# A change to a kernel

A Trainium2 kernel in Tile for eight cores. Each change is traced through the code before it is run; then its result is given, and at the end why.

## The reference

~~~python
import jax, jax.numpy as jnp
from jax import lax
import numpy as np
D_MODEL = 2048
BATCH = 1
SEQ = 256
DEPTH = 2
N_MIXERS = 2
BLOCK = 128
NEG_INF = -1e30
RMS_EPS = 1e-6
FOX_HEAD_DIM = 64
FOX_HEADS = D_MODEL // FOX_HEAD_DIM
FOX_WIDTH = FOX_HEADS * FOX_HEAD_DIM
FOX_IN = 4 * FOX_WIDTH + FOX_HEADS
SWA_HEAD_DIM = 64
SWA_Q_HEADS = D_MODEL // SWA_HEAD_DIM
SWA_KV_HEADS = SWA_Q_HEADS // 8
SWA_GROUP = SWA_Q_HEADS // SWA_KV_HEADS
SWA_WINDOW = 128
SWA_WIDTH = SWA_Q_HEADS * SWA_HEAD_DIM
SWA_KV_WIDTH = SWA_KV_HEADS * SWA_HEAD_DIM
SWA_IN = 2 * SWA_WIDTH + 2 * SWA_KV_WIDTH
ROPE_THETA = 500000.0
ROT_DIM = SWA_HEAD_DIM // 4
N_FOX_LAYERS = (DEPTH + 1) // 2
N_SWA_LAYERS = DEPTH // 2
kernel_name = "fox_swa_sink_interleaved_gated_hybrid"
def rmsnorm(x, g):
    x32 = x.astype(jnp.float32)
    y = x32 * lax.rsqrt(jnp.mean(x32 * x32, axis=-1, keepdims=True) + RMS_EPS)
    return (y * g.astype(jnp.float32)).astype(x.dtype)
def partial_rope(x, pos):
    half = ROT_DIM // 2
    inv_freq = ROPE_THETA ** (-jnp.arange(half, dtype=jnp.float32) / half)
    ang = pos[:, None] * inv_freq[None, :]
    cos = jnp.cos(ang)[None, :, None, :]
    sin = jnp.sin(ang)[None, :, None, :]
    x32 = x.astype(jnp.float32)
    x1, x2 = x32[..., :half], x32[..., half:ROT_DIM]
    rot = jnp.concatenate([x1 * cos - x2 * sin, x2 * cos + x1 * sin], axis=-1)
    return jnp.concatenate([rot.astype(x.dtype), x[..., ROT_DIM:]], axis=-1)
def fox_attention(q, k, v, log_f):
    B, S, H, d = q.shape
    nb = S // BLOCK
    scale = d ** -0.5
    c = jnp.cumsum(log_f, axis=1).transpose(0, 2, 1)
    kf = k.astype(jnp.float32)
    key_pos = jnp.arange(S)
    qb = q.reshape(B, nb, BLOCK, H, d).transpose(1, 0, 2, 3, 4)
    cb = c.reshape(B, H, nb, BLOCK).transpose(2, 0, 1, 3)
    def one_block(args):
        qi, ci, i = args
        s = jnp.einsum('bqhd,bkhd->bhqk', qi.astype(jnp.float32), kf) * scale
        s = s + ci[..., None] - c[:, :, None, :]
        qpos = i * BLOCK + jnp.arange(BLOCK)
        mask = key_pos[None, :] <= qpos[:, None]
        s = jnp.where(mask[None, None], s, NEG_INF)
        p = jax.nn.softmax(s, axis=-1).astype(v.dtype)
        return jnp.einsum('bhqk,bkhd->bqhd', p, v)
    out = lax.map(one_block, (qb, cb, jnp.arange(nb)))
    return out.transpose(1, 0, 2, 3, 4).reshape(B, S, H * d)
def swa_attention(q, k, v, sinks):
    B, S = q.shape[:2]
    nb = S // BLOCK
    scale = SWA_HEAD_DIM ** -0.5
    qb = q.reshape(B, nb, BLOCK, SWA_KV_HEADS, SWA_GROUP, SWA_HEAD_DIM)
    def band(t):
        tp = jnp.pad(t, ((0, 0), (BLOCK, 0), (0, 0), (0, 0)))
        tp = tp.reshape(B, nb + 1, BLOCK, SWA_KV_HEADS, SWA_HEAD_DIM)
        return jnp.concatenate([tp[:, :-1], tp[:, 1:]], axis=2)
    kw, vw = band(k), band(v)
    s = jnp.einsum('bnqhgd,bnkhd->bnhgqk', qb.astype(jnp.float32), kw.astype(jnp.float32)) * scale
    t_loc = jnp.arange(BLOCK)[:, None]
    j_loc = jnp.arange(2 * BLOCK)[None, :]
    diff = t_loc + BLOCK - j_loc
    key_abs = (jnp.arange(nb)[:, None, None] - 1) * BLOCK + j_loc[None]
    mask = (diff >= 0)[None] & (diff < SWA_WINDOW)[None] & (key_abs >= 0)
    s = jnp.where(mask[None, :, None, None], s, NEG_INF)
    sink = sinks.astype(jnp.float32).reshape(SWA_KV_HEADS, SWA_GROUP)[None, None, :, :, None, None]
    m = jnp.maximum(jnp.max(s, axis=-1, keepdims=True), sink)
    e = jnp.exp(s - m)
    denom = jnp.sum(e, axis=-1, keepdims=True) + jnp.exp(sink - m)
    p = (e / denom).astype(v.dtype)
    o = jnp.einsum('bnhgqk,bnkhd->bnqhgd', p, vw)
    return o.reshape(B, S, SWA_WIDTH)
def setup_float32(seed: int = 0) -> dict:
    key = jax.random.key(0)
    ks = jax.random.split(key, 10)
    x = jax.random.normal(ks[0], (BATCH, SEQ, D_MODEL), jnp.float32)
    norm_g = 1.0 + 0.02 * jax.random.normal(ks[1], (DEPTH, D_MODEL), jnp.float32)
    fox_w_in = jax.random.normal(ks[2], (N_FOX_LAYERS, D_MODEL, FOX_IN), jnp.float32) * D_MODEL ** -0.5
    fox_b_f = (jnp.linspace(1.0, 6.0, FOX_HEADS, dtype=jnp.float32)[None, :]
               + 0.1 * jax.random.normal(ks[3], (N_FOX_LAYERS, FOX_HEADS), jnp.float32))
    fox_w_out = jax.random.normal(ks[4], (N_FOX_LAYERS, FOX_WIDTH, D_MODEL), jnp.float32) * FOX_WIDTH ** -0.5
    swa_w_in = jax.random.normal(ks[5], (N_SWA_LAYERS, D_MODEL, SWA_IN), jnp.float32) * D_MODEL ** -0.5
    swa_sinks = 0.5 * jax.random.normal(ks[6], (N_SWA_LAYERS, SWA_Q_HEADS), jnp.float32)
    swa_w_out = jax.random.normal(ks[7], (N_SWA_LAYERS, SWA_WIDTH, D_MODEL), jnp.float32) * SWA_WIDTH ** -0.5
    final_g = 1.0 + 0.02 * jax.random.normal(ks[8], (D_MODEL,), jnp.float32)
    return {"x": x, "norm_g": norm_g, "fox_w_in": fox_w_in, "fox_b_f": fox_b_f,
            "fox_w_out": fox_w_out, "swa_w_in": swa_w_in, "swa_sinks": swa_sinks,
            "swa_w_out": swa_w_out, "final_g": final_g}
def reference_float32(x, norm_g, fox_w_in, fox_b_f, fox_w_out, swa_w_in, swa_sinks, swa_w_out, final_g):
    B, S, _ = x.shape
    pos = jnp.arange(S, dtype=jnp.float32)
    for i in range(DEPTH):
        h = rmsnorm(x, norm_g[i])
        j = i // N_MIXERS
        if i % N_MIXERS == 0:
            p = h @ fox_w_in[j]
            W = FOX_WIDTH
            q = p[..., :W].reshape(B, S, FOX_HEADS, FOX_HEAD_DIM)
            k = p[..., W:2 * W].reshape(B, S, FOX_HEADS, FOX_HEAD_DIM)
            v = p[..., 2 * W:3 * W].reshape(B, S, FOX_HEADS, FOX_HEAD_DIM)
            gate = p[..., 3 * W:4 * W]
            log_f = jax.nn.log_sigmoid(p[..., 4 * W:].astype(jnp.float32) + fox_b_f[j].astype(jnp.float32))
            y = fox_attention(q, k, v, log_f)
            w_out = fox_w_out[j]
        else:
            p = h @ swa_w_in[j]
            WQ, WK = SWA_WIDTH, SWA_KV_WIDTH
            q = p[..., :WQ].reshape(B, S, SWA_Q_HEADS, SWA_HEAD_DIM)
            k = p[..., WQ:WQ + WK].reshape(B, S, SWA_KV_HEADS, SWA_HEAD_DIM)
            v = p[..., WQ + WK:WQ + 2 * WK].reshape(B, S, SWA_KV_HEADS, SWA_HEAD_DIM)
            gate = p[..., WQ + 2 * WK:]
            q = partial_rope(q, pos)
            k = partial_rope(k, pos)
            y = swa_attention(q, k, v, swa_sinks[j])
            w_out = swa_w_out[j]
        y = y * jax.nn.silu(gate)
        x = x + y @ w_out
    return rmsnorm(x, final_g)
_drawn_inputs = setup_float32
def setup_float32(seed=0):
    import zlib
    import numpy as np
    out = dict(_drawn_inputs(seed))
    spreads = {}
    factors = {'norm_g': 6.62, 'swa_sinks': 60.662, 'final_g': 8.166}
    for name, (base, spread) in spreads.items():
        noise = np.random.default_rng([zlib.crc32(name.encode()), seed]).standard_normal(out[name].shape)
        drawn = base * np.exp(spread * noise) if base else spread * noise
        out[name] = __import__('jax').numpy.asarray(drawn.astype(out[name].dtype))
    for name, factor in factors.items():
        out[name] = (out[name] * factor).astype(out[name].dtype)
    return out
def setup_inputs():
    return {k: jnp.asarray(v).astype(jnp.bfloat16) for k, v in setup_float32(0).items()}
def reference(**inputs):
    out = reference_float32(**{k: v.astype(jnp.float32) for k, v in inputs.items()})
    return jax.tree.map(lambda v: v.astype(jnp.bfloat16), out)
~~~

## The kernel

This version passes the check below. Parts that the changes do not touch are left out, as marked.

~~~python
import numpy as np
from concourse import mybir, bass
import concourse.tile as tile
BF = mybir.dt.bfloat16
F16 = mybir.dt.float16
F32 = mybir.dt.float32
AF = mybir.ActivationFunctionType
ALU = mybir.AluOpType
AX = mybir.AxisListType
NEG = -1e30
EPS = 1e-6
CS = 16.0
ALL8 = ("core_a", "core_b", "hbm")
def input_shard_spec():
    return {
        "fox_w_out": (None, None, ALL8),
        "swa_w_out": (None, None, ALL8),
        "final_g": (ALL8,),
        "x": (None, None, ALL8),
        "norm_g": (None, ALL8),
        "fox_b_f": (None, ALL8),
        "swa_sinks": (None, ALL8),
    }
# ... lines 24 to 35 left out
def kernel(tc, ins, outs):
# ... lines 37 to 45 left out
    DVE, ACT, POOL, PE = nc.vector, nc.scalar, nc.gpsimd, nc.tensor
    SYNC = mybir.DependencyInfo(mybir.DependencyClass.Sync, mybir.DependencyReason.DATA)
    from contextlib import ExitStack
    with ExitStack() as es:
        P = es.enter_context(tc.sbuf_pool(name="sb", bufs=1))
        PS = es.enter_context(tc.psum_pool(name="ps", bufs=8))
        def sb(shape, dt, name):
            return P.tile(shape, dt, name=name)
        def ps(shape, dt, name):
            return PS.tile(shape, dt, name=name, tag="bank")
        SY, SC = nc.sync, nc.scalar
        es.enter_context(tc.manual_schedule(engines=None))
        x_o = sb([128, 2, 256], BF, "x_o")
        ident = sb([128, 128], BF, "ident")
        gc = sb([128, 4], BF, "gc")
        wfo = sb([128, 2, 32], BF, "wfo")
        bf_b = sb([128, 4], BF, "bf_b")
# ... lines 63 to 65 left out
        SY.dma_start(out=x_o[:], in_=x_d.rearrange("(b p) c -> p b c", p=128))
        SC.dma_start(out=gc[:, 0:2], in_=ins["norm_g"][0].rearrange("(m p) -> p m", p=128))
        SC.dma_start(out=bf_b[:], in_=ins["fox_b_f"][0].partition_broadcast(128))
        ACT.preload_act_table_set("natural_log_exp_and_others")
        wqk = sb([128, 2, 8, 2, 256], BF, "wqk")
        wv = sb([128, 2, 8, 256], BF, "wv")
        wg = sb([128, 2, 8, 256], BF, "wg")
        wo1 = sb([128, 2, 8, 256], BF, "wo1")
# ... lines 74 to 76 left out
        def rows(w):
            return w.rearrange("(r m p) c -> p m r c", p=128, m=2)
        wq_v = rows(wi1[:, bass.ds(pid * 256, 256)])
        wk_v = rows(wi1[:, bass.ds(pid * 256 + 2048, 256)])
        wv_v = rows(wi1[:, bass.ds(pid * 256 + 4096, 256)])
        wg_v = rows(wi1[:, bass.ds(pid * 256 + 6144, 256)])
# ... lines 83 to 86 left out
        g2_v = rows(wi2[:, bass.ds(pid * 256 + 2560, 256)])
        wo1_v, wo2_v = rows(wo1_d), rows(wo2_d)
        quarters = [(m, slice(4 * j, 4 * j + 4)) for m in range(2) for j in range(2)]
        queue = []
        def load(out, in_, behind=None):
            d = SY.dma_start(out=out, in_=in_)
            queue.append(d)
            if behind is None and len(queue) > 4:
                behind = queue[-5]
            if behind is not None:
                tc.add_manual_dep(d.ins, behind.ins.name, SYNC)
        m, s = quarters[0]
        load(wqk[:, m, s, 0, :], wq_v[:, m, s, :])
        SY.dma_start(out=wfo[:], in_=wi1[bass.ds(pid * 256, 256), 8192:8224].rearrange("(m p) c -> p m c", p=128))
        load(wqk[:, m, s, 1, :], wk_v[:, m, s, :])
        wz = sb([128, 256], BF, "wz")
        DVE.memset(wz[:], 0.0)
        mask_c, mask_w, tri_b = (sb([128, 128], BF, n) for n in ("mask_c", "mask_w", "tri_b"))
        cosA, sinA = sb([128, 2, 5, 16], F32, "cosA"), sb([128, 2, 5, 16], F32, "sinA")
        mask2 = mask_c[:].unsqueeze(1).to_broadcast([128, 2, 128])
        mc4 = sb([128, 4, 129], BF, "mc4")
        mw4 = sb([128, 4, 128], BF, "mw4")
        kP = sb([128, 4, 256], F16, "kP")
        vP = sb([128, 2, 4, 128], F16, "vP")
        qP = sb([128, 4, 256], F16, "qP")
        CT = sb([128, 2, 128], F16, "CT")
        sum_row = [(1 - h % 2) * 64 + (h // 2) * 32 for h in range(4)]
        k2P = sb([128, 2, 256], F16, "k2P")
        v2P = [sb([128, 4, 64], F16, f"v2P{b}") for b in range(2)]
        mhalf = sb([128, 2], F32, "mhalf")
        ones_b = sb([128, 1], BF, "ones_b")
        ones_w = sb([128, 128], BF, "ones_w")
        ones_s = sb([128, 128], BF, "ones_s")
        ch = sb([128, 128], F16, "ch")
# ... lines 121 to 131 left out
        pall = [sb([128, 8, 1], F32, f"pall_{b}") for b in range(2)]
        fall = [sb([128, 8, 256], BF, f"fall_{b}") for b in range(2)]
        cols2 = [((0, 128), (128, 128)), ((0, 128), (128, 64), (192, 64))]
        sall = [sb([128, 8, len(cols2[b])], F32, f"sall_{b}") for b in range(2)]
        xT = [sb([128, 8, 256], F16, f"xT_{m}") for m in range(2)]
        fxa = sb([128, 8, 10], F32, "fxa")
        uall = [sb([128, 8, 64], F16, f"uall_{b}") for b in range(2)]
        dests = [*uall, *xT, fxa, *yall1[0], *yall1[1], *xall[0], *xall[1], *yall2[0], *yall2[1]]
        cc = es.enter_context(tc.collective(replica_groups=[list(range(8))], shared_outs=[d[:] for d in dests + pall + sall + fall], sems=len(dests) + 5))
        sem_of = {id(d): cc.sems[i] for i, d in enumerate(dests)}
        sem_out = [cc.sems[len(dests):len(dests) + 2], cc.sems[len(dests) + 2:len(dests) + 5]]
        def send(s, ap, src, **pattern):
            return cc.remote_dma_broadcast_einops(ap, src, remote_sem=s, **(pattern or {"repeat": "R p f -> S p R f"}))
        def gather(dst, src, **pattern):
            s = sem_of[id(dst)]
            cc.wait_inc(s, send(s, dst[:], src, **pattern), acquire=[dst[:]])
        def row_diags(r, n, name):
            hi, lo = sb([128, n], BF, name + "_hi"), sb([128, n], F32, name + "_lo")
            dg = sb([128, n, 2, 128], BF, name + "_dg")
            DVE.tensor_copy(hi[:], r)
            DVE.tensor_tensor(out=lo[:], in0=r, in1=hi[:], op=ALU.subtract)
            hf = sb([128, n], F32, name + "_hf")
            DVE.tensor_copy(hf[:], hi[:])
            for b in range(n):
                for i, c in enumerate((hf, lo)):
                    DVE.tensor_scalar(out=dg[:, b, i, :], in0=ident[:], scalar1=c[:, b:b + 1], scalar2=None, op0=ALU.mult)
            return dg
        def row_mm(dst, dg):
            n = dg.shape[1]
            for b in range(n):
                for i in range(2):
                    PE.matmul(dst[:, b * 128:(b + 1) * 128], lhsT=ones_w[:], rhs=dg[:, b, i, :], start=(b == 0 and i == 0), stop=(b == n - 1 and i == 1))
        warm_ps = ps([128, 256], F32, "warm_ps")
        def warm(n):
            for _ in range(n):
                PE.matmul(warm_ps[:], lhsT=wz[:, 0:128], rhs=wz[:], start=True, stop=True)
        def select(out, in_, op, sign, fill):
            POOL.affine_select(out=out[:], in_=in_, compare_op=op, fill=fill, base=0, pattern=[[-sign, 128]], channel_multiplier=sign)
        select(ident, wz[:, 0:128], ALU.not_equal, 1, 1.0)
        select(tri_b, ones_s[:], ALU.is_ge, -1, 0.0)
        select(mask_c, wz[:, 0:128], ALU.is_ge, 1, NEG)
        POOL.memset(ones_b[:], 1.0)
        POOL.memset(cmul[:, 0:1], 1.0 / 2048)
        POOL.memset(cmul[:, 1:2], 64.0 / 2048)
        POOL.memset(cadd[:, 0:1], EPS)
        POOL.memset(cadd[:, 1:2], 64.0 * EPS)
        warm(10)
        gT = sb([128, 4], F32, "gT")
        DVE.tensor_copy(gT[:, 0:2], gc[:, 0:2])
        xTo = sb([128, 2, 256], F16, "xTo")
        for m in range(2):
            pt = ps([128, 256], BF, "xtp")
            for b in range(2):
                PE.transpose(pt[:, b * 128:(b + 1) * 128], x_o[:, b, m * 128:(m + 1) * 128], ident[:])
            DVE.tensor_scalar(out=xTo[:, m, :], in0=pt[:], scalar1=gT[:, m:m + 1], scalar2=None, op0=ALU.mult)
            if m == 0:
                gather(xT[m], xTo[:, m, :])
        warm(5)
        fps = ps([128, 2, 32], F32, "fps")
        for b in range(2):
            for m in range(2):
                PE.matmul(fps[:, b, :], lhsT=xTo[:, m, b * 128:(b + 1) * 128], rhs=wfo[:, m, :], start=m == 0, stop=m == 1)
        fmsg = sb([128, 8, 2, 5], F32, "fmsg")
        ssq = sb([128, 2], F32, "ssq")
        sqj = [sb([128, 256], F32, f"sqj{b}") for b in range(2)]
        for b in range(2):
            sq_done = DVE.scalar_tensor_tensor(out=sqj[b][:], in0=x_o[:, b, :], scalar=1.0, in1=x_o[:, b, :], op0=ALU.mult, op1=ALU.mult, accum_out=ssq[:, b:b + 1])
        DVE.tensor_copy(fmsg[:, :, :, 4], ssq[:].unsqueeze(1).to_broadcast([128, 8, 2]))
        DVE.tensor_copy(fmsg[:, :, :, 0:4], fps[:].rearrange("p b (s h) -> p s b h", s=8))
        gather(fxa, fmsg[:].rearrange("p s b c -> p s (b c)"), rearrange="R P S F -> S P R F")
        POOL.tensor_copy(ch[:], ident[:])
        warm(4)
        qps = ps([128, 2, 256], F32, "qps")
        kps = ps([128, 2, 256], F32, "kps")
        def qk_proj(m, rs, between=None):
            for qk, dst in ((0, qps), (1, kps)):
                if qk == 1 and between is not None:
                    between()
                for r in rs:
                    for c in range(2):
                        PE.matmul(dst[:, c, :], lhsT=wqk[:, m, r, qk, c * 128:(c + 1) * 128], rhs=xT[m][:, r, :],
                                  start=(m == 0 and r == 0 and c == 0), stop=(m == 1 and r == 7 and c == 1))
        fx = sb([128, 2, 5], F32, "fx")
        fx_done = DVE.tensor_reduce(out=fx[:].rearrange("p b c -> p (b c)"), in_=fxa[:].rearrange("p r c -> p c r"), axis=AX.X, op=ALU.add)
        m, s = quarters[1]
        load(wqk[:, m, s, 0, :], wq_v[:, m, s, :], sq_done)
        load(wqk[:, m, s, 1, :], wk_v[:, m, s, :])
        for m, s in quarters[2:]:
            load(wqk[:, m, s, 0, :], wq_v[:, m, s, :])
            load(wqk[:, m, s, 1, :], wk_v[:, m, s, :], fx_done if s.start == 0 else None)
        SY.dma_start(out=gc[:, 2:4], in_=ins["norm_g"][1].rearrange("(m p) -> p m", p=128))
        SY.dma_start(out=sk_b[:], in_=ins["swa_sinks"][0].partition_broadcast(128))
        for w_t, view in ((wv, wv_v), (wg, wg_v), (wo1, wo1_v)):
            for m, s in quarters:
                load(w_t[:, m, s, :], view[:, m, s, :])
        w2_parts = [lambda m, behind=None, j=j: load(w2[:, m, 4 * j:4 * j + 4, 0:256], q2_v[:, m, 4 * j:4 * j + 4, :], behind) for j in range(2)]
        w2_parts.append(lambda m, behind=None: load(w2[:, m, :, 256:320], u2_v[:, m, :, :], behind))
        for part in w2_parts:
            part(0)
        SY.dma_start(out=cf[:], in_=cf_d[:, :])
        SY.dma_start(out=cu[:], in_=cu_d[bass.ds(odd * 128, 128), :])
        xg_done = []
        ms = sb([128, 2], F32, "ms")
        rstd = sb([128, 2], F32, "rstd")
        DVE.tensor_scalar(out=ms[:], in0=fx[:, :, 4], scalar1=1.0 / 2048, scalar2=EPS, op0=ALU.mult, op1=ALU.add)
        POOL.tensor_tensor(out=rstd[:], in0=ms[:], in1=mhalf[:], op=ALU.pow)
        gather(xT[1], xTo[:, 1, :])
        POOL.memset(qP[:], 0.0)
        for h, r0 in enumerate(sum_row):
            POOL.memset(qP[r0:r0 + 3, h, :], -CS)
        select(mask_w, wz[:, 0:128], ALU.is_gt, -1, NEG)
        z = sb([128, 2, 4], F32, "z")
        for b in range(2):
            DVE.scalar_tensor_tensor(out=z[:, b, :], in0=fx[:, b, 0:4], scalar=rstd[:, b:b + 1], in1=bf_b[:], op0=ALU.mult, op1=ALU.add)
        az = sb([128, 2, 4], F32, "az")
        DVE.scalar_tensor_tensor(out=az[:], in0=z[:], scalar=-1.0, in1=z[:], op0=ALU.mult, op1=ALU.min)
        ez = sb([128, 2, 4], F32, "ez")
        ACT.activation(out=ez[:], in_=az[:], func=AF.Exp)
        lz = sb([128, 2, 4], F32, "lz")
        ACT.activation(out=lz[:], in_=ez[:], func=AF.Ln, bias=1.0)
        ACT.preload_act_table_set("exp_and_others")
        dg1 = row_diags(rstd[:], 2, "r1")
        LF = sb([128, 2, 3, 4], BF, "LF")
        lf, lr = sb([128, 2, 4], F32, "lf"), sb([128, 2, 4], F32, "lr")
        DVE.scalar_tensor_tensor(out=lf[:], in0=z[:], scalar=0.0, in1=lz[:], op0=ALU.min, op1=ALU.subtract)
        DVE.tensor_copy(LF[:, :, 0, :], lf[:])
        DVE.tensor_tensor(out=lr[:], in0=lf[:], in1=LF[:, :, 0, :], op=ALU.subtract)
        DVE.tensor_copy(LF[:, :, 1, :], lr[:])
        DVE.tensor_tensor(out=LF[:, :, 2, :], in0=lr[:], in1=LF[:, :, 1, :], op=ALU.subtract)
        lfb = [LF[:, b].rearrange("p i h -> p (i h)") for b in range(2)]
        cps = ps([128, 2, 12], F32, "cps")
        rps = ps([128, 256], F32, "rps")
        rbc = sb([128, 256], F32, "rbc")
        cs, rem = sb([128, 2, 4], F32, "cs"), sb([128, 2, 4], F32, "rem")
        def sums():
            PE.matmul(cps[:, 0, :], lhsT=tri_b[:], rhs=lfb[0], start=True, stop=False)
            PE.matmul(cps[:, 1, :], lhsT=ones_s[:], rhs=lfb[0], start=False, stop=False)
            PE.matmul(cps[:, 1, :], lhsT=tri_b[:], rhs=lfb[1], start=False, stop=True)
            DVE.tensor_reduce(out=cs[:], in_=cps[:].rearrange("p b (i h) -> p b h i", i=3), axis=AX.X, op=ALU.add)
            def piece(i, e):
                return CT[:, :, (1 - e) * 64 + i:(1 - e) * 64 + i + 33:32], slice(e, 4, 2)
            src = cs
            for i in range(3):
                for e in range(2):
                    dst, hs = piece(i, e)
                    DVE.tensor_copy(dst, src[:, :, hs])
                if i < 2:
                    for e in range(2):
                        dst, hs = piece(i, e)
                        DVE.tensor_tensor(out=rem[:, :, hs], in0=src[:, :, hs], in1=dst, op=ALU.subtract)
                    src = rem
        def sum_rows():
            cpt = ps([128, 256], F16, "cpt")
            for b in range(2):
                PE.transpose(cpt[:, b * 128:(b + 1) * 128], CT[:, b, :], ch[:])
            for h, r0 in enumerate(sum_row):
                ACT.activation(out=kP[r0:r0 + 3, h, :], in_=cpt[r0:r0 + 3, :], func=AF.Copy)
        qk_proj(0, range(4))
        qk_proj(0, range(4, 8))
        row_mm(rps, dg1)
        ACT.activation(out=rbc[:], in_=rps[:], func=AF.Copy)
        POOL.tensor_copy(mc4[:, :, 0:128], mask_c[:].unsqueeze(1).to_broadcast([128, 4, 128]))
        POOL.tensor_copy(mc4[:, :, 128], sk_b[:])
        POOL.tensor_copy(mw4[:, :, 1:128], mask_w[:, 1:128].unsqueeze(1).to_broadcast([128, 4, 127]))
        POOL.tensor_copy(mw4[:, :, 0], sk_b[:])
        sums()
        qk_proj(1, range(4))
        qk_proj(1, range(4, 8), sum_rows)
        def halves_out(dst, src, c, scale):
            for e in range(2):
                r = slice(e * 64, e * 64 + 64)
                DVE.scalar_tensor_tensor(out=dst[r, 2 * c + e, :], in0=src[r, c, :], scalar=scale, in1=rbc[r], op0=ALU.mult, op1=ALU.mult)
        vps = [ps([128, 256], F32, f"vps{b}") for b in range(2)]
        def v_proj(m, rs):
            for r in rs:
                for b in range(2):
                    PE.matmul(vps[b][:], lhsT=xT[m][:, r, b * 128:(b + 1) * 128], rhs=wv[:, m, r, :],
                              start=(m == 0 and r == 0), stop=(m == 1 and r == 7))
        def v_out(b):
            src = vps[b][:].rearrange("p (r e d) -> p r e d", r=2, e=2)
            for e in range(2):
                ACT.activation(out=vP[:, b, e::2, e * 64:e * 64 + 64], in_=src[:, :, e, :], func=AF.Copy, scale=rstd[:, b:b + 1])
        class Gate:
            def __init__(self, name):
                self.h, self.t, self.g = (sb([128, 128], F32, name + n) for n in "htg")
            def mm(self, w, b, c, xs, between=None):
                self.gp = ps([128, 128], F32, "gp")
                for m in range(2):
                    if m == 1 and between is not None:
                        between()
                    for r in range(8):
                        PE.matmul(self.gp[:], lhsT=w[:, m, r, c * 128:(c + 1) * 128], rhs=xs(m, r), start=(m == 0 and r == 0), stop=(m == 1 and r == 7))
                return self
            def half(self, r_row, tanh=True):
                DVE.scalar_tensor_tensor(out=self.h[:], in0=self.gp[:], scalar=0.5, in1=r_row, op0=ALU.mult, op1=ALU.mult)
                if tanh:
                    self.tanh()
                return self
            def tanh(self):
                ACT.activation(out=self.t[:], in_=self.h[:], func=AF.Tanh)
            def out(self, eng=DVE):
                if eng is DVE:
                    DVE.scalar_tensor_tensor(out=self.g[:], in0=self.t[:], scalar=1.0, in1=self.h[:], op0=ALU.add, op1=ALU.mult)
                else:
                    POOL.tensor_tensor(out=self.g[:], in0=self.t[:], in1=self.h[:], op=ALU.mult)
                    POOL.tensor_tensor(out=self.g[:], in0=self.g[:], in1=self.h[:], op=ALU.add)
        def gate1(b, c):
            return Gate(f"g1_{b}{c}").mm(wg, b, c, lambda m, r: xT[m][:, r, b * 128:(b + 1) * 128]).half(rbc[:, b * 128:(b + 1) * 128])
        class Pair:
            def __init__(self, b, c, lay):
                self.b, self.c, self.lay, self.h0 = b, c, lay, 2 * c
                self.name = f"a{lay}_{b}{c}"
                self.nk = 128 * (b + 1) + (1 if lay == 2 and b == 0 else 0)
                self.k0 = 1 if lay == 2 and b == 1 else 0
                self.n = 128 * (b + 1)
                self.e = sb([128, 2, self.nk], F16, self.name + "_e")
                self.p = sb([128, 2, self.n], F16, self.name + "_p") if lay == 2 else self.e
                self.ngm, self.sums, self.rc = (sb([128, 2], F32, self.name + n) for n in ("_ngm", "_sum", "_rc"))
                if self.k0:
                    POOL.memset(self.p[:, :, 0:1], 0.0)
            def mm(self):
                b, h0 = self.b, self.h0
                sp = self.sp = ps([128, 2, self.nk], F32, "sp")
                if self.lay == 1:
                    for i in range(2):
                        PE.matmul(sp[:, i, :], lhsT=qP[:, h0 + i, b * 128:(b + 1) * 128], rhs=kP[:, h0 + i, 0:self.n], start=i == 0, stop=False)
                    PE.matmul(sp[:, :, b * 128:], lhsT=ident[:], rhs=mask2, start=False, stop=True)
                    return
                if b == 0:
                    PE.matmul(sp[:], lhsT=ident[:], rhs=mc4[:, h0:h0 + 2, :], start=True, stop=False)
                else:
                    PE.matmul(sp[:, :, 0:128], lhsT=ident[:], rhs=mw4[:, h0:h0 + 2, :], start=True, stop=False)
                    PE.matmul(sp[:, :, 128:256], lhsT=ident[:], rhs=mask2, start=False, stop=False)
                for i in range(2):
                    PE.matmul(sp[:, i, self.k0:self.n], lhsT=q2T[b][:, self.c, :], rhs=k2P[:, i, self.k0:self.n], start=False, stop=i == 1)
            def red(self):
                DVE.tensor_reduce(out=self.ngm[:], in_=self.sp[:], axis=AX.X, op=ALU.max, negate=True)
            def exp(self):
                for i in range(2):
                    ACT.activation(out=self.e[:, i, :], in_=self.sp[:, i, :], func=AF.Exp, bias=self.ngm[:, i:i + 1], accum_out=self.sums[:, i:i + 1])
            def norm(self):
                DVE.reciprocal(self.rc[:], self.sums[:])
                for i in range(2):
                    DVE.tensor_scalar(out=self.p[:, i, self.k0:self.n], in0=self.e[:, i, self.k0:self.n], scalar1=self.rc[:, i:i + 1], scalar2=None, op0=ALU.mult)
            def tr(self, on_act):
                nb = self.b + 1
                self.pT = sb([128, 2, nb, 128], F16, self.name + "_pT")
                tp = ps([128, 2, nb, 128], F16, "tp")
                for i in range(2):
                    for kb in range(nb):
                        PE.transpose(tp[:, i, kb, :], self.p[:, i, kb * 128:(kb + 1) * 128], ch[:])
                if on_act:
                    ACT.activation(out=self.pT[:], in_=tp[:], func=AF.Copy)
                else:
                    DVE.tensor_copy(self.pT[:], tp[:])
            def values(self):
                self.yp = ps([128, 128], F32, "yp")
                for i in range(2):
                    for kb in range(self.b + 1):
                        v = vP[:, kb, self.h0 + i, :] if self.lay == 1 else v2P[kb][:].rearrange("p (e a) d -> p e (a d)", e=2)[:, i, :]
                        PE.matmul(self.yp[:], lhsT=v, rhs=self.pT[:, i, kb, :], start=(i == 0 and kb == 0), stop=(i == 1 and kb == self.b))
            def send(self, gate, dst):
                ys = sb([128, 128], F16, self.name + "_ys")
                self.done = DVE.tensor_tensor(out=ys[:], in0=self.yp[:], in1=gate.g[:], op=ALU.mult)
                gather(dst[self.b][self.c], ys[:])
        halves_out(qP, qps, 0, 0.125)
        halves_out(qP, qps, 1, 0.125)
        halves_out(kP, kps, 0, 1.0)
        halves_out(kP, kps, 1, 1.0)
        v_proj(0, range(4))
        a00, a01, a10, a11 = [Pair(b, c, 1) for b in range(2) for c in range(2)]
        a00.mm(), a10.mm()
        a00.red(), a00.exp()
        a10.red(), a10.exp()
        a01.mm(), a11.mm()
        a01.red(), a01.exp()
        a00.norm()
        a11.red(), a11.exp()
        a10.norm()
        a01.norm()
        a11.norm()
        v_proj(0, range(4, 8))
        v_proj(1, range(8))
        v_out(0)
        g00 = gate1(0, 0)
        a00.tr(False)
        g00.out()
        a01.tr(False)
        v_out(1)
        g01 = gate1(0, 1)
        a00.values(), a00.send(g00, yall1)
        g01.out()
        a01.values(), a01.send(g01, yall1)
        w2_parts[0](1, a01.done)
        for tab, i in ((cosA, 0), (sinA, 32)):
            POOL.tensor_copy(tab[:, :, 0:4, :], cf[:, i:i + 32].rearrange("p (b f) -> p b f", b=2).unsqueeze(2).to_broadcast([128, 2, 4, 16]))
            POOL.tensor_copy(tab[:, :, 4, :], cu[:, i:i + 32].rearrange("p (b f) -> p b f", b=2))
        a10.tr(False)
        g10 = gate1(1, 0)
        a11.tr(True)
        g10.out()
        a10.values(), a10.send(g10, yall1)
        w2_parts[1](1, a10.done)
        g11 = gate1(1, 1)
        a11.values()
        g11.out()
        a11.send(g11, yall1)
        w2_parts[2](1, a11.done)
        x1b = [[sb([128, 128], F16, f"x1b_{b}{c}") for c in range(2)] for b in range(2)]
        sq = [[sb([128, 128], BF, f"sq_{b}{c}") for c in range(2)] for b in range(2)]
        DVE.tensor_copy(gT[:, 2:4], gc[:, 2:4])
        sent = [None, None]
        def out1(b, c, between=None):
            op = ps([128, 128], F32, "op")
            PE.matmul(op[:], lhsT=x_o[:, b, c * 128:(c + 1) * 128], rhs=ident[:], start=True, stop=False)
# ... lines 447 to 460 left out
        def part_sum(b):
            pp = ps([128, 1], F32, "pp")
            for c in range(2):
                PE.matmul(pp[:], lhsT=sq[b][c][:], rhs=ones_b[:], start=c == 0, stop=c == 1)
            part = sb([128, 1], F32, f"part_{b}")
            DVE.tensor_copy(part[:], pp[:])
            s1, inc = sent[b]
            cc.wait_inc(s1, inc + send(s1, pall[b][:], part[:]), acquire=[xall[b][1][:], pall[b][:]])
# ... lines 469 to 478 left out
        def rstd_pow(tot, name):
            ms_, r2 = sb([128, 2], F32, name + "_m"), sb([128, 2], F32, name)
            DVE.scalar_tensor_tensor(out=ms_[:], in0=cmul[:], scalar=tot, in1=cadd[:], op0=ALU.mult, op1=ALU.add)
            POOL.tensor_tensor(out=r2[:], in0=ms_[:], in1=mhalf[:], op=ALU.pow)
            return r2
        def rstd2(b):
            ss = sb([128, 1], F32, f"ss2_{b}")
            DVE.tensor_reduce(out=ss[:], in_=pall[b][:, :, 0], axis=AX.X, op=ALU.add)
            return rstd_pow(ss[:], f"r2_{b}")
        qps2, kvps2 = [None, None], [None, None]
        def qkv2(b, m, between=None):
            if m == 0:
                qps2[b], kvps2[b] = ps([128, 256], F32, "qp"), ps([128, 64], F32, "kvp")
            for r in range(8):
                if r == 5 and between is not None:
                    between()
                for dst, w in ((qps2[b], w2[:, m, r, 0:256]), (kvps2[b], w2[:, m, r, 256:320])):
                    PE.matmul(dst[:], lhsT=xall[b][m][:, r, :], rhs=w, start=(m == 0 and r == 0), stop=(m == 1 and r == 7))
        def rope_u(b, r2):
            kvp = kvps2[b]
            qk = sb([128, 5, 64], F16, f"qk_{b}")
            DVE.tensor_scalar(out=qk[:, 4, :], in0=kvp[:], scalar1=r2[:, 0:1], scalar2=None, op0=ALU.mult)
            ra, rr = sb([128, 5, 16], F32, f"ra_{b}"), sb([128, 5, 16], F32, f"rr_{b}")
            done = rope(DVE, b, slice(4, 5), qk, ra, rr)
            gather(uall[b], qk[:, 4, :])
            qks[b] = qk, ra, rr
            return done
        def rope(eng, b, hs, qk, ra, rr):
            eng.tensor_tensor(out=ra[:, hs], in0=qk[:, hs, 0:16], in1=cosA[:, b, hs], op=ALU.mult)
            eng.tensor_tensor(out=rr[:, hs, 0:8], in0=qk[:, hs, 8:16], in1=sinA[:, b, hs, 0:8], op=ALU.mult)
            eng.tensor_tensor(out=rr[:, hs, 8:16], in0=qk[:, hs, 0:8], in1=sinA[:, b, hs, 8:16], op=ALU.mult)
            return eng.tensor_tensor(out=qk[:, hs, 0:16], in0=ra[:, hs], in1=rr[:, hs], op=ALU.add)
        def rope_q(b, r2):
            qk, ra, rr = qks[b]
            ACT.activation(out=qk[:, 0:4, :], in_=qps2[b][:].rearrange("p (h d) -> p h d", h=4), func=AF.Copy, scale=r2[:, 1:2])
            rope(POOL, b, slice(0, 4), qk, ra, rr)
        def kv_in(b):
            kk[b] = sb([128, 2, 64], F16, f"kk_{b}")
            DVE.tensor_copy(kk[b][:], uall[b][:, bass.ds(kvh * 2, 1), :].to_broadcast([128, 2, 64]))
            POOL.tensor_copy(v2P[b][:, 0::3, :], uall[b][:, bass.ds(kvh * 2 + 1, 1), :].to_broadcast([128, 2, 64]))
        def row2(b, dg):
            rp2 = ps([128, 128], F32, "rp2")
            row_mm(rp2, dg)
            rb2[b] = sb([128, 128], F32, f"rb2_{b}")
            ACT.activation(out=rb2[b][:], in_=rp2[:], func=AF.Copy)
        def qk_transpose(b):
            ktp, qtp = ps([128, 128], F16, "ktp"), ps([128, 2, 128], F16, "qtp")
            for m in range(2):
                PE.transpose(qtp[:, m, :], qks[b][0][:, 2 * m:2 * m + 2, :].rearrange("p h d -> p (h d)"), ch[:])
            PE.transpose(ktp[:], kk[b][:].rearrange("p h d -> p (h d)"), ch[:])
            q2 = sb([128, 2, 128], F16, f"q2T_{b}")
            ACT.activation(out=q2[:], in_=qtp[:], func=AF.Copy)
            for e in range(2):
                DVE.tensor_copy(k2P[e * 64:e * 64 + 64, e, b * 128:(b + 1) * 128], ktp[e * 64:e * 64 + 64, :])
            q2T[b] = q2
        def gate2(b, c, between=None):
            return Gate(f"g2_{b}{c}").mm(w2g, b, c, lambda m, r: xall[b][m][:, r, :], between)
        class Out2:
            def __init__(self, b, n, fs):
                self.b, self.n, self.fs = b, n, fs
                c0, self.w = cols2[b][n]
                self.cols = slice(c0, c0 + self.w)
            def mm(self, m):
                b, c0 = self.b, self.cols.start
                if m == 0:
                    self.fp = ps([128, self.w], F32, "fp")
                    PE.matmul(self.fp[:], lhsT=x1b[b][c0 // 128][:], rhs=ch[:, c0 % 128:c0 % 128 + self.w], start=True, stop=False)
                for r in range(8):
                    PE.matmul(self.fp[:], lhsT=yall2[b][m][:, r, :], rhs=wo2[:, m, r, self.cols], start=False, stop=(m == 1 and r == 7))
            def send(self):
                b, n = self.b, self.n
                fm, fj = sb([128, self.w], BF, f"fm_{b}{n}"), sb([128, self.w], BF, f"fj_{b}{n}")
                DVE.tensor_tensor(out=fm[:], in0=self.fp[:], in1=gf_b[:, self.cols], op=ALU.mult)
                ACT.activation(out=fj[:], in_=self.fp[:], func=AF.Square, accum_out=self.fs[:, n:n + 1])
                s, dst = sem_out[b][n], fall[b][:, :, self.cols]
                inc = send(s, dst, fm[:])
                if n < len(cols2[b]) - 1:
                    cc.wait_inc(s, inc, acquire=[dst])
                else:
                    cc.wait_inc(s, inc + send(s, sall[b][:], self.fs[:]), acquire=[dst, sall[b][:]])
            def run(self):
                self.mm(0), self.mm(1), self.send()
        def finish(b):
            n = 8 * len(cols2[b])
            ss, sj, ln, rf = (sb([128, n], F32, f"{nm}_{b}") for nm, n in (("ssf", 1), ("sj", n), ("lnf", 1), ("rf", 1)))
            ACT.activation(out=sj[:], in_=sall[b][:].rearrange("p r c -> p (r c)"), func=AF.Copy, accum_out=ss[:])
            ACT.activation(out=ln[:], in_=ss[:], func=AF.Ln, scale=1.0 / 2048, bias=cadd[:, 0:1])
            ACT.activation(out=rf[:], in_=ln[:], func=AF.Exp, scale=-0.5)
            return rf
        def store(b, rf, q, r0, n):
            o = sb([128, n * 256], BF, f"o_{b}_{r0}")
            DVE.tensor_scalar(out=o[:], in0=fall[b][:, r0:r0 + n].rearrange("p r c -> p (r c)"), scalar1=rf[:, 0:1], scalar2=None, op0=ALU.mult)
            q.dma_start(out=out_d[b * 128:(b + 1) * 128, r0 * 256:(r0 + n) * 256], in_=o[:])
        b00, b01, b10, b11 = [Pair(b, c, 2) for b in range(2) for c in range(2)]
        r20 = rstd2(0)
        qkv2(0, 0, lambda: part_sum(1))
        dg20 = row_diags(r20[:, 0:1], 1, "r20")
        qkv2(0, 1)
        r21 = rstd2(1)
        rope_u(0, r20)
        rope_q(0, r20)
        qkv2(1, 0)
        row2(0, dg20)
        dg21 = row_diags(r21[:, 0:1], 1, "r21")
        qkv2(1, 1)
        kv_in(0)
        u_done = rope_u(1, r21)
        load(gf_b[:], ins["final_g"][:].partition_broadcast(128), u_done)
        for i, (m, s) in enumerate(quarters):
            load(wo2[:, m, s, :], wo2_v[:, m, s, :], u_done if i < 3 else None)
        rope_q(1, r21)
        qk_transpose(0)
        row2(1, dg21)
        g20 = gate2(0, 0)
        b00.mm(), b01.mm()
        b00.red(), b00.exp()
        kv_in(1)
        b01.red()
        g20.half(rb2[0][:], False)
        g21 = gate2(0, 1, lambda: qk_transpose(1))
        b01.exp()
# ... lines 600 to 608 left out
        def first_values():
            b00.values(), b00.send(g20, yall2)
            b01.tr(True)
            b11.red(), b11.exp()
# ... lines 613 to 616 left out
        g30.half(rb2[1][:])
        g30.out(POOL)
        g31 = gate2(1, 1, lambda: b10.tr(True))
        b11.norm()
        g31.half(rb2[1][:])
        f00 = Out2(0, 0, fs0)
        f00.mm(0)
        b11.tr(False)
        b10.values(), b10.send(g30, yall2)
        f00.mm(1)
        g31.out()
        ACT.preload_act_table_set("natural_log_exp_and_others")
        b11.values(), b11.send(g31, yall2)
        f00.send()
        Out2(0, 1, fs0).run()
        Out2(1, 0, fs1).run()
        rf0 = finish(0)
        Out2(1, 1, fs1).run()
        Out2(1, 2, fs1).run()
        store(0, rf0, SY, 0, 4), store(0, rf0, SY, 4, 4)
        rf1 = finish(1)
        store(1, rf1, SY, 0, 1)
        store(1, rf1, SC, 1, 2)
        store(1, rf1, SY, 3, 2)
        store(1, rf1, SC, 5, 3)
~~~

## The check

Each version is built for the chip and then run in the instruction-level simulator with its race detector on. The run must end, and the outputs must be finite and agree with the reference within bounds. A version can fail by a data race, a semaphore race, a deadlock, NaN or inf, wrong values, a read of memory that it has not written, or a refusal by the build. The simulator fills memory that was never written with NaN and refuses most reads of bytes that still belong to an earlier tile. Tile gives a tile its slot at its first write; tiles of one tag take their slots in the order in which the code first writes them, while other ready work may be reordered; a deadlock over slots is found when the kernel is built.

## Change 1, to the kernel above

~~~diff
--- before.py
+++ after.py
@@ -98,7 +98,7 @@
         m, s = quarters[0]
         load(wqk[:, m, s, 0, :], wq_v[:, m, s, :])
         SY.dma_start(out=wfo[:], in_=wi1[bass.ds(pid * 256, 256), 8192:8224].rearrange("(m p) c -> p m c", p=128))
-        load(wqk[:, m, s, 1, :], wk_v[:, m, s, :])
+        load(wqk[:, m, 0:2, 1, :], wk_v[:, m, 0:2, :])
         wz = sb([128, 256], BF, "wz")
         DVE.memset(wz[:], 0.0)
         mask_c, mask_w, tri_b = (sb([128, 128], BF, n) for n in ("mask_c", "mask_w", "tri_b"))
@@ -146,21 +146,12 @@
             s = sem_of[id(dst)]
             cc.wait_inc(s, send(s, dst[:], src, **pattern), acquire=[dst[:]])
         def row_diags(r, n, name):
-            hi, lo = sb([128, n], BF, name + "_hi"), sb([128, n], F32, name + "_lo")
-            dg = sb([128, n, 2, 128], BF, name + "_dg")
-            DVE.tensor_copy(hi[:], r)
-            DVE.tensor_tensor(out=lo[:], in0=r, in1=hi[:], op=ALU.subtract)
-            hf = sb([128, n], F32, name + "_hf")
-            DVE.tensor_copy(hf[:], hi[:])
+            dg = sb([128, n, 128], F16, name + "_dg")
             for b in range(n):
-                for i, c in enumerate((hf, lo)):
-                    DVE.tensor_scalar(out=dg[:, b, i, :], in0=ident[:], scalar1=c[:, b:b + 1], scalar2=None, op0=ALU.mult)
+                DVE.tensor_scalar(out=dg[:, b, :], in0=ch[:], scalar1=r[:, b:b + 1], scalar2=None, op0=ALU.mult)
             return dg
         def row_mm(dst, dg):
-            n = dg.shape[1]
-            for b in range(n):
-                for i in range(2):
-                    PE.matmul(dst[:, b * 128:(b + 1) * 128], lhsT=ones_w[:], rhs=dg[:, b, i, :], start=(b == 0 and i == 0), stop=(b == n - 1 and i == 1))
+            PE.matmul(dst[:], lhsT=ones_w[:], rhs=dg[:].rearrange("p b t -> p (b t)"), start=True, stop=True)
         warm_ps = ps([128, 256], F32, "warm_ps")
         def warm(n):
             for _ in range(n):
@@ -183,9 +174,10 @@
             pt = ps([128, 256], BF, "xtp")
             for b in range(2):
                 PE.transpose(pt[:, b * 128:(b + 1) * 128], x_o[:, b, m * 128:(m + 1) * 128], ident[:])
-            DVE.tensor_scalar(out=xTo[:, m, :], in0=pt[:], scalar1=gT[:, m:m + 1], scalar2=None, op0=ALU.mult)
+            x_done = DVE.tensor_scalar(out=xTo[:, m, :], in0=pt[:], scalar1=gT[:, m:m + 1], scalar2=None, op0=ALU.mult)
             if m == 0:
                 gather(xT[m], xTo[:, m, :])
+                load(wqk[:, 0, 2:4, 1, :], wk_v[:, 0, 2:4, :], x_done)
         warm(5)
         fps = ps([128, 2, 32], F32, "fps")
         for b in range(2):
@@ -213,16 +205,34 @@
                                   start=(m == 0 and r == 0 and c == 0), stop=(m == 1 and r == 7 and c == 1))
         fx = sb([128, 2, 5], F32, "fx")
         fx_done = DVE.tensor_reduce(out=fx[:].rearrange("p b c -> p (b c)"), in_=fxa[:].rearrange("p r c -> p c r"), axis=AX.X, op=ALU.add)
+        ms = sb([128, 2], F32, "ms")
+        rstd = sb([128, 2], F32, "rstd")
+        DVE.tensor_scalar(out=ms[:], in0=fx[:, :, 4], scalar1=1.0 / 2048, scalar2=EPS, op0=ALU.mult, op1=ALU.add)
+        POOL.tensor_tensor(out=rstd[:], in0=ms[:], in1=mhalf[:], op=ALU.pow)
+        z = sb([128, 2, 4], F32, "z")
+        for b in range(2):
+            z_done = DVE.scalar_tensor_tensor(out=z[:, b, :], in0=fx[:, b, 0:4], scalar=rstd[:, b:b + 1], in1=bf_b[:], op0=ALU.mult, op1=ALU.add)
+        az = sb([128, 2, 4], F32, "az")
+        nz = sb([128, 2, 4], F32, "nz")
+        POOL.tensor_scalar(out=nz[:], in0=z[:], scalar1=-1.0, scalar2=None, op0=ALU.mult)
+        gather(xT[1], xTo[:, 1, :])
+        DVE.tensor_tensor(out=az[:], in0=z[:], in1=nz[:], op=ALU.min)
+        POOL.memset(qP[:], 0.0)
+        for h, r0 in enumerate(sum_row):
+            POOL.memset(qP[r0:r0 + 3, h, :], -CS)
+        select(mask_w, wz[:, 0:128], ALU.is_gt, -1, NEG)
         m, s = quarters[1]
         load(wqk[:, m, s, 0, :], wq_v[:, m, s, :], sq_done)
         load(wqk[:, m, s, 1, :], wk_v[:, m, s, :])
+        for m, s in quarters[:2]:
+            load(wv[:, m, s, :], wv_v[:, m, s, :])
         for m, s in quarters[2:]:
             load(wqk[:, m, s, 0, :], wq_v[:, m, s, :])
-            load(wqk[:, m, s, 1, :], wk_v[:, m, s, :], fx_done if s.start == 0 else None)
+            load(wqk[:, m, s, 1, :], wk_v[:, m, s, :], z_done if s.start == 0 else None)
         SY.dma_start(out=gc[:, 2:4], in_=ins["norm_g"][1].rearrange("(m p) -> p m", p=128))
         SY.dma_start(out=sk_b[:], in_=ins["swa_sinks"][0].partition_broadcast(128))
-        for w_t, view in ((wv, wv_v), (wg, wg_v), (wo1, wo1_v)):
-            for m, s in quarters:
+        for w_t, view, qs in ((wv, wv_v, quarters[2:]), (wg, wg_v, quarters), (wo1, wo1_v, quarters)):
+            for m, s in qs:
                 load(w_t[:, m, s, :], view[:, m, s, :])
         w2_parts = [lambda m, behind=None, j=j: load(w2[:, m, 4 * j:4 * j + 4, 0:256], q2_v[:, m, 4 * j:4 * j + 4, :], behind) for j in range(2)]
         w2_parts.append(lambda m, behind=None: load(w2[:, m, :, 256:320], u2_v[:, m, :, :], behind))
@@ -231,20 +241,6 @@
         SY.dma_start(out=cf[:], in_=cf_d[:, :])
         SY.dma_start(out=cu[:], in_=cu_d[bass.ds(odd * 128, 128), :])
         xg_done = []
-        ms = sb([128, 2], F32, "ms")
-        rstd = sb([128, 2], F32, "rstd")
-        DVE.tensor_scalar(out=ms[:], in0=fx[:, :, 4], scalar1=1.0 / 2048, scalar2=EPS, op0=ALU.mult, op1=ALU.add)
-        POOL.tensor_tensor(out=rstd[:], in0=ms[:], in1=mhalf[:], op=ALU.pow)
-        gather(xT[1], xTo[:, 1, :])
-        POOL.memset(qP[:], 0.0)
-        for h, r0 in enumerate(sum_row):
-            POOL.memset(qP[r0:r0 + 3, h, :], -CS)
-        select(mask_w, wz[:, 0:128], ALU.is_gt, -1, NEG)
-        z = sb([128, 2, 4], F32, "z")
-        for b in range(2):
-            DVE.scalar_tensor_tensor(out=z[:, b, :], in0=fx[:, b, 0:4], scalar=rstd[:, b:b + 1], in1=bf_b[:], op0=ALU.mult, op1=ALU.add)
-        az = sb([128, 2, 4], F32, "az")
-        DVE.scalar_tensor_tensor(out=az[:], in0=z[:], scalar=-1.0, in1=z[:], op0=ALU.mult, op1=ALU.min)
         ez = sb([128, 2, 4], F32, "ez")
         ACT.activation(out=ez[:], in_=az[:], func=AF.Exp)
         lz = sb([128, 2, 4], F32, "lz")
@@ -294,6 +290,13 @@
         POOL.tensor_copy(mc4[:, :, 128], sk_b[:])
         POOL.tensor_copy(mw4[:, :, 1:128], mask_w[:, 1:128].unsqueeze(1).to_broadcast([128, 4, 127]))
         POOL.tensor_copy(mw4[:, :, 0], sk_b[:])
+        vps = [ps([128, 256], F32, f"vps{b}") for b in range(2)]
+        def v_proj(m, rs):
+            for r in rs:
+                for b in range(2):
+                    PE.matmul(vps[b][:], lhsT=xT[m][:, r, b * 128:(b + 1) * 128], rhs=wv[:, m, r, :],
+                              start=(m == 0 and r == 0), stop=(m == 1 and r == 7))
+        v_proj(0, range(8))
         sums()
         qk_proj(1, range(4))
         qk_proj(1, range(4, 8), sum_rows)
@@ -301,12 +304,6 @@
             for e in range(2):
                 r = slice(e * 64, e * 64 + 64)
                 DVE.scalar_tensor_tensor(out=dst[r, 2 * c + e, :], in0=src[r, c, :], scalar=scale, in1=rbc[r], op0=ALU.mult, op1=ALU.mult)
-        vps = [ps([128, 256], F32, f"vps{b}") for b in range(2)]
-        def v_proj(m, rs):
-            for r in rs:
-                for b in range(2):
-                    PE.matmul(vps[b][:], lhsT=xT[m][:, r, b * 128:(b + 1) * 128], rhs=wv[:, m, r, :],
-                              start=(m == 0 and r == 0), stop=(m == 1 and r == 7))
         def v_out(b):
             src = vps[b][:].rearrange("p (r e d) -> p r e d", r=2, e=2)
             for e in range(2):
@@ -398,7 +395,7 @@
         halves_out(qP, qps, 1, 0.125)
         halves_out(kP, kps, 0, 1.0)
         halves_out(kP, kps, 1, 1.0)
-        v_proj(0, range(4))
+        v_proj(1, range(4))
         a00, a01, a10, a11 = [Pair(b, c, 1) for b in range(2) for c in range(2)]
         a00.mm(), a10.mm()
         a00.red(), a00.exp()
@@ -410,14 +407,13 @@
         a10.norm()
         a01.norm()
         a11.norm()
-        v_proj(0, range(4, 8))
-        v_proj(1, range(8))
+        v_proj(1, range(4, 8))
         v_out(0)
         g00 = gate1(0, 0)
         a00.tr(False)
         g00.out()
+        v_out(1)
         a01.tr(False)
-        v_out(1)
         g01 = gate1(0, 1)
         a00.values(), a00.send(g00, yall1)
         g01.out()
@@ -558,6 +554,12 @@
                     cc.wait_inc(s, inc + send(s, sall[b][:], self.fs[:]), acquire=[dst, sall[b][:]])
             def run(self):
                 self.mm(0), self.mm(1), self.send()
+        def total(b):
+            ms_ = sb([128, 1], F32, f"msf_{b}")
+            ss = sb([128, 1], F32, f"ssf_{b}")
+            DVE.tensor_reduce(out=ss[:], in_=sall[b][:], axis=AX.XY, op=ALU.add)
+            DVE.tensor_scalar(out=ms_[:], in0=ss[:], scalar1=1.0 / 2048, scalar2=EPS, op0=ALU.mult, op1=ALU.add)
+            return ms_
         def finish(b):
             n = 8 * len(cols2[b])
             ss, sj, ln, rf = (sb([128, n], F32, f"{nm}_{b}") for nm, n in (("ssf", 1), ("sj", n), ("lnf", 1), ("rf", 1)))
@@ -630,12 +632,11 @@
         f00.send()
         Out2(0, 1, fs0).run()
         Out2(1, 0, fs1).run()
-        rf0 = finish(0)
         Out2(1, 1, fs1).run()
+        rf0 = sb([128, 1], F32, "rf_0")
+        POOL.tensor_tensor(out=rf0[:], in0=total(0)[:], in1=mhalf[:, 0:1], op=ALU.pow)
         Out2(1, 2, fs1).run()
         store(0, rf0, SY, 0, 4), store(0, rf0, SY, 4, 4)
         rf1 = finish(1)
-        store(1, rf1, SY, 0, 1)
-        store(1, rf1, SC, 1, 2)
-        store(1, rf1, SY, 3, 2)
-        store(1, rf1, SC, 5, 3)
+        for i in range(4):
+            store(1, rf1, (SY, SC)[i % 2], 2 * i, 2)
~~~

### Trace

1. The diff, in order.
 - First `wk` load: narrowed to `wqk[:, m, 0:2, 1, :]`.
 - `row_diags`/`row_mm`: the bf16 hi/lo pair becomes one F16 diagonal built from `ch`, with one matmul into `rps` or `rp2`.
 - xT loop: names `x_done` and adds the load of `wqk[:, 0, 2:4, 1, :]`.
 - fx block: `ms`, `rstd`, `z`, `az` move ahead of the loads, `nz` is new on POOL, and `gather(xT[1], ...)`, the `qP` memsets and `mask_w` follow it.
 - Loads: `wv` quarters 0-1 come before the `wqk` m=1 quarters, and `z_done` replaces `fx_done`.
 - `v_proj(0, range(8))` and `vps` move ahead of `sums()`; later `v_proj` calls shrink; `v_out(1)` moves up by one call.
 - Tail: `total(b)` plus a POOL power replace `finish(0)`; four stores of two ranks each for b=1.

2. Is every part of `wqk` still written before it is read? `quarters[0]` is (0, 0:4). The k half is now 0:2 plus 2:4, and quarter 1 brings 4:8. `qk_proj(0, range(4))` reads r=0..3 with qk=1, all covered. The source `wk_v[:, 0, 2:4, :]` has the same [128, 2, 256] shape as its destination. Coverage closes.

3. Load order on SY: index 0 is wq q0, then `wfo`, index 1 is wk 0:2, index 2 is wk 2:4 behind `x_done`, index 3 is wq q1 behind `sq_done`. Index 4 is wk q1: the queue holds 5, so `queue[-5]` is index 0. Indices 5 and 6 are `wv` q0 and q1, behind 1 and 2; index 7 is wq q2 behind 3; index 8 is wk q2 behind `z_done`. Can a wait close a cycle? `x_done` needs `x_o`, `gc`, `gT` and `ident`; `x_o` precedes it on SY and `gc` comes over SC. `sq_done` needs `x_o` only. `z_done` needs `fxa` from all cores, `bf_b` and `rstd`; `fxa` needs `fmsg`, hence `wfo`, which SY issues before any of these waits. No core needs a load after index 8 to send `fxa`. No cycle.

4. The new DVE and POOL chain. DVE: `fx`, `ms`, then `z` for b=0,1, then `az`. POOL: `rstd` by pow, then `nz`, then `gather(xT[1], ...)`. `z` waits on `rstd`, the earlier POOL instruction; `nz` waits on `z`; `az` waits on `nz`. The handoffs alternate forward only. Does the gather, if POOL issues it, hold up its own input? `xTo[:, 1, :]` is written in the xT loop, and `z` does not read `xT[1]`. Every core sends its `fxa` message before this point, so no core waits on a peer that waits on it. `mhalf` is filled in a left-out place, as for the old `rstd`.

5. Value of `az`: `nz` = -z and min(z, -z) = -|z|, the same as the old `z * -1 min z`. Both operands are F32 in SBUF, so POOL touches no PSUM. `LF` is downstream unchanged.

6. `row_diags`: `ch` is written by `POOL.tensor_copy(ch[:], ident[:])` before the first call at `dg1`. `r[:, b:b + 1]` on `rstd[:]` is [128, 1] F32; on `r20[:, 0:1]` with n=1, b=0 it is the same column. Off-diagonal products are 0 times a finite number. `row_mm` reads `dg` as 256 columns for `rps` [128, 256] and 128 columns for `rp2` [128, 128]; 1024 bytes of F32 fits one 2 KiB bank. `start=True, stop=True` overwrites. bf16 `ones_w` against F16 `dg` is a mix like `wqk` (BF) against `xT` (F16), and the sum has one nonzero term per column. `ones_w` is filled in left-out lines and was already the lhsT.

7. Is F16 enough for `rstd`? x is about unit normal, so `rstd` is near 1 and rounds by at most about 2^-11 relative. Scores before softmax have a spread near 6.6*6.6*8/8, about 44, so a key's rounding moves a typical score by about 0.01 to 0.02. `kP`, `qP` and `xT` are already F16 with the same rounding. In layer 2 `rb2` only scales gates. The error resembles that already present, and the output is bf16.

8. PSUM slots, eight of tag "bank". First writes now go warm_ps, xtp, xtp, fps, qps, kps, rps, vps0, vps1, cps, cpt, then four `sp`. When vps1 is written, the xtp and fps tiles have had their last reads. Even counting warm_ps as still held, the live set at cpt is warm_ps, qps, kps, vps0, vps1, cpt: six, with rps freed by the `rbc` copy. With rps still unread it is seven, and that copy waits only on PE work already issued.

9. Then, should slots rotate strictly, the `sp` tiles need qps and kps back. `halves_out` for both stands before `a00.mm()`, on DVE, needing `rbc` and finished projections. `v_proj(1, range(4))` uses already-held banks. Should slots rotate strictly, tp of `a00.tr` would take vps1's bank, whose reader `v_out(1)` is written after it. Does that block for ever? `v_out(1)` is on ACT after g00's tanh, which needs `g00.half` on DVE, before the `a00.tr` copy on DVE. Nothing in ACT's way depends on tp, and `v_proj(1, range(4, 8))` is earlier on PE. The wait would resolve.

10. `v_proj` accumulation: m=0, r=0..7 first, start at r=0; then m=1, r=0..3 and 4..7, stop at r=7. Each (m, r) occurs once, and vps0 and vps1 sit in separate banks, so a start clears no other group's written bits; the Trainium skill's PSUM page gives the clear as the 2 KiB bank by quadrants. `wv` m=0 arrives by indices 5 and 6, ahead of the `z_done` wait. `wv` m=1 is loaded by `quarters[2:]`; all four quarters occur once. `vP` still gets both blocks before `values()`: `v_out(1)` precedes `a00.values()`.

11. PE order: `row_mm`, `v_proj(0, ...)`, `sums()`, `qk_proj(1, ...)`. `cps` needs `LF` from DVE and ACT, none of which wait on PE work after this point.

12. `total(0)`: `sall[0]` is [128, 8, 2] F32, reduced over XY to [128, 1]; the wait comes from `acquire=[dst, sall[b][:]]` on `Out2(0, 1)`. Every core sends that before its own `total(0)`, so DVE and POOL waiting there hold back no peer's (0, 1) message. The power takes `mhalf[:, 0:1]` against [128, 1]: (sum/2048 + EPS)^-0.5, equal to the old Ln/Exp. The names `ssf_0` and `msf_0` clash with nothing, since `finish` runs only for b=1 and makes `ssf_1`. Semaphore counts and increments are unchanged; the consuming engine differs.

13. Stores: b=1 covers ranks 0-1, 2-3, 4-5, 6-7, names `o_1_0`, `o_1_2`, `o_1_4`, `o_1_6`, disjoint columns, the same total bytes. `store(0, ...)` reads `rf0`, written by POOL earlier. SBUF falls overall, as each `dg` halves.

14. Left out: the `mhalf`, `ones_w` and zero fills, part of `out1`; nothing printed in the diff alters them. The riskiest new access is the early `v_proj(0, range(8))` read of `wv`, closed by `load(wv[:, m, s, :], wv_v[:, m, s, :])` over `quarters[:2]`. No fault was found; the remaining doubt is F16 rounding of `rstd` and slot pressure, both small. The forecast is that the version passes.

Verdict before the run: it passes the check (chance of passing: 88 in 100).

### Result

The version gave wrong values.

~~~text
AssertionError: relative error 2.130752e-02 > 2e-2
assert 0.021307522418037128 < 0.02
~~~

## Trying a fix

The check reports relative error 0.021307522418037128 against the bound 2e-2: values finite, barely past it, so rounding rather than a lost load. Step 7 weighed this rounding but dismissed it. `dg = sb([128, n, 128], F16, ...)` rounds `rstd` to 11 significant bits; the old pair, bf16 head plus bf16 remainder, kept about 16. `row_mm` writes the rounded row into `rps`, and the ACT copy takes it to `rbc`, which scales `qP`, `kP` and the gates. With norm_g near 6.62, scores spread near 44, so a key's error, up to 2^-11 relative, moves typical scores by about 0.01 and large ones more, before `Exp`. `az`, the `v_proj` order and `total` keep their arithmetic or improve on it. The repair can supply the remainder term; placing it in `row_diags` and `row_mm` also covers both layer 2 calls.

~~~diff
--- before.py
+++ after.py
@@ -147,10 +147,15 @@
             cc.wait_inc(s, send(s, dst[:], src, **pattern), acquire=[dst[:]])
         def row_diags(r, n, name):
-            dg = sb([128, n, 128], F16, name + "_dg")
+            hi, lo = sb([128, n], BF, name + "_hi"), sb([128, n], F32, name + "_lo")
+            dg = sb([128, 2, n, 128], BF, name + "_dg")
+            DVE.tensor_copy(hi[:], r)
+            DVE.tensor_tensor(out=lo[:], in0=r, in1=hi[:], op=ALU.subtract)
             for b in range(n):
-                DVE.tensor_scalar(out=dg[:, b, :], in0=ch[:], scalar1=r[:, b:b + 1], scalar2=None, op0=ALU.mult)
+                for i, c in enumerate((r, lo[:])):
+                    DVE.tensor_scalar(out=dg[:, i, b, :], in0=ident[:], scalar1=c[:, b:b + 1], scalar2=None, op0=ALU.mult)
             return dg
         def row_mm(dst, dg):
-            PE.matmul(dst[:], lhsT=ones_w[:], rhs=dg[:].rearrange("p b t -> p (b t)"), start=True, stop=True)
+            for i in range(2):
+                PE.matmul(dst[:], lhsT=ones_w[:], rhs=dg[:, i].rearrange("p b t -> p (b t)"), start=i == 0, stop=i == 1)
         warm_ps = ps([128, 256], F32, "warm_ps")
         def warm(n):
~~~

Multiplying `ident` by `r` into bf16 gives the same head as the copy in `hi`, and `lo` adds the remainder, so `rbc` and `rb2` regain the values of the passing kernel, while the full-width matmuls stay. Both matmuls write the same columns of one bank, start first and stop second, so they accumulate cleanly. The diagonals take no more SBUF than in the passing kernel. The remaining risk is a second, smaller numerical shift elsewhere, or a later failure that the values hid. Chance of passing: 91 in 100.

The patched version passed the check.

The pass supports the rounding as the fault and the patch cures it, though it was not run on a chip. It gives up the single F16 diagonal from `ch` and the single matmul, in all three `row_diags` calls; no run shows that layer 2 needs that. The try's "by about 0.01" fits about half the largest error: at the full 2^-11 a score of 44 moves by 44 × 2^-11, which is 0.021. That `total` keeps or improves accuracy was not tested alone.

## Why change 1 failed

The deciding rule comes from the stored dtype and the bound: a factor rounded once per token is common to all 64 dimensions of a head, so the error multiplies the whole query-key product and does not average out. Before the change, the remainder `lo` protected these lines. The rounding follows from the dtype, so a chip would likely lose the same accuracy (not run).

The trace in hindsight. Step 7 had the place and dismissed it. It said "`kP`, `qP` and `xT` are already F16 with the same rounding". That was assumed: those roundings are independent per element and partly cancel over 64 or 2048 terms, while the rounding of `rstd` is common to a whole token. Step 7 also reckoned with a "typical score" at the spread of 44, though softmax weight sits on the largest of up to 256 scores. At an estimated 120 (not run), such a score is nearly three times as sensitive to a fixed relative error. The closing remark that "the output is bf16" bounds nothing, since the error enters before `Exp`.

The printed code showed the hazard. The removed `hi`/`lo` pair kept more than F16 precision, `halves_out` multiplies both operands by `rbc`, and `factors = {'norm_g': 6.62, ...}` enlarges the scores. Step 14 repeated the dismissal as "small". Step 7's reading that `rb2` only scales gates in layer 2 agrees with the printed code; the patched version restored the remainder there too, so its run does not test whether F16 would do.

To carry over. When a change rounds a per-token scale that feeds attention scores, treat the error as common to all head dimensions and multiply it by the largest scores, not by a typical one, before calling it small.
